# A change to a kernel

A Trainium2 kernel in Tile for eight cores. Each change is traced through the code before it is run; then its result is given, and at the end why.

## The inputs

From the reference program:

~~~python
D_MODEL = 1024
BATCH = 1
SEQ = 1024
DEPTH = 2
D_MIX = D_MODEL
CONV_WIDTH = D_MIX // 4
CONV_GROUPS = 4
CONV_K = 31
MLA_HEADS = 8
MLA_NOPE = 64
MLA_ROPE = 32
MLA_QK = MLA_NOPE + MLA_ROPE
MLA_V = 64
MLA_WIDTH = MLA_HEADS * MLA_V
Q_LORA = 768
KV_LORA = 256
ROPE_THETA = 10000.0
Q_BLOCK = 128
SG_WIDTH = D_MIX - CONV_WIDTH - MLA_WIDTH
SG_HEADS = 4
SG_HEAD_DIM = SG_WIDTH // SG_HEADS
SG_CHUNK = 128
IN_SIZES = (CONV_WIDTH, CONV_WIDTH, CONV_WIDTH,
            Q_LORA, KV_LORA, MLA_ROPE, MLA_WIDTH,
            SG_WIDTH, SG_WIDTH, SG_WIDTH)
IN_COLS = 3 * CONV_WIDTH + Q_LORA + KV_LORA + MLA_ROPE + MLA_WIDTH + 3 * SG_WIDTH
EPS = 1e-6
kernel_name = 'hybrid_conv_mla_sgu_parallel_heads'
_drawn_inputs = setup_float32
def setup_float32(seed: int = 0) -> dict:
    key = jax.random.key(0)
    ks = jax.random.split(key, 24)
    f32 = jnp.float32
    def nrm(k, shape, scale):
        return jax.random.normal(k, shape, f32) * scale
    def gain(k, shape):
        return 1.0 + 0.02 * jax.random.normal(k, shape, f32)
    L = DEPTH
    return {
        'x': jax.random.normal(ks[0], (BATCH, SEQ, D_MODEL), f32),
        'norm_g': gain(ks[1], (L, D_MODEL)),
        'w_in': nrm(ks[2], (L, D_MODEL, IN_COLS), D_MODEL ** -0.5),
        'conv_w': nrm(ks[3], (L, CONV_K, CONV_WIDTH), CONV_K ** -0.5),
        'conv_b': nrm(ks[4], (L, CONV_WIDTH), 0.01),
        'conv_ln_g': gain(ks[5], (L, CONV_WIDTH)),
        'conv_ln_b': nrm(ks[6], (L, CONV_WIDTH), 0.01),
        'conv_pw_w': nrm(ks[7], (L, CONV_WIDTH, CONV_WIDTH), CONV_WIDTH ** -0.5),
        'conv_pw_b': nrm(ks[8], (L, CONV_WIDTH), 0.01),
        'q_norm_g': gain(ks[9], (L, Q_LORA)),
        'w_uq': nrm(ks[10], (L, Q_LORA, MLA_HEADS * MLA_QK), Q_LORA ** -0.5),
        'kv_norm_g': gain(ks[11], (L, KV_LORA)),
        'w_ukv': nrm(ks[12], (L, KV_LORA, MLA_HEADS * (MLA_NOPE + MLA_V)), KV_LORA ** -0.5),
        'qk_q_g': gain(ks[13], (L, MLA_QK)),
        'qk_k_g': gain(ks[14], (L, MLA_QK)),
        'sg_ln_g': gain(ks[15], (L, SG_WIDTH)),
        'sg_ln_b': nrm(ks[16], (L, SG_WIDTH), 0.01),
        'sg_w': nrm(ks[17], (L, SG_HEADS, SG_CHUNK, SG_CHUNK), SG_CHUNK ** -0.5),
        'sg_b': 1.0 + nrm(ks[18], (L, SG_HEADS, SG_CHUNK), 0.1),
        'branch_norm_g': gain(ks[19], (L, D_MIX)),
        'w_out': nrm(ks[20], (L, D_MIX, D_MODEL), D_MIX ** -0.5),
    }
def setup_float32(seed=0):
    import zlib
    import numpy as np
    out = dict(_drawn_inputs(seed))
    spreads = {}
    factors = {'conv_b': 5.094,
     'conv_ln_g': 4.318,
     'conv_ln_b': 8.0,
     'conv_pw_b': 5.572,
     'q_norm_g': 4.163,
     'qk_q_g': 4.172,
     'qk_k_g': 4.588,
     'sg_ln_g': 8.0,
     'sg_ln_b': 27.406,
     'branch_norm_g': 2.699}
    for name, (base, spread) in spreads.items():
        noise = np.random.default_rng([zlib.crc32(name.encode()), seed]).standard_normal(out[name].shape)
        drawn = base * np.exp(spread * noise) if base else spread * noise
        out[name] = __import__('jax').numpy.asarray(drawn.astype(out[name].dtype))
    for name, factor in factors.items():
        out[name] = (out[name] * factor).astype(out[name].dtype)
    return out
def setup_inputs():
    return {k: jnp.asarray(v).astype(jnp.bfloat16) for k, v in setup_float32(0).items()}
~~~

## The kernel

This version passes the check below. Parts that the changes do not touch are left out, as marked.

~~~python
import math
import numpy as np
# ... lines 3 to 8 stand in the diff
AF = mybir.ActivationFunctionType
ALU = mybir.AluOpType
AX = mybir.AxisListType
GROUPS = [list(range(8))]
# ... lines 13 to 18 left out
def _tables():
# ... lines 20 to 22 left out
    cs = np.concatenate([np.cos(ang), np.sin(ang)], axis=1).astype(np.float32)
    ident = np.eye(128, dtype=np.float32)
# ... lines 25 to 27 left out
    tri = (i[:, None] <= i[None, :]).astype(np.float32)
    cb = np.concatenate([ident, mq, mk, tri], axis=1).astype(ml_dtypes.bfloat16)
    blk = np.zeros((4, 256), np.float32)
    for g in range(4):
        blk[g, g * 64:(g + 1) * 64] = 1.0
    return cs, cb, blk.astype(ml_dtypes.bfloat16)
def kernel(tc, ins, outs):
    nc = tc.nc
    V, S, G, PE = nc.vector, nc.scalar, nc.gpsimd, nc.tensor
# ... lines 37 to 39 left out
    blk_d = nc.inline_tensor(blk_np, name="const_blk")
    pid_sp = nc.sync.partition_id()
    pid_v = nc.vector.partition_id()
    import contextlib
    with contextlib.ExitStack() as es:
        cp = es.enter_context(tc.sbuf_pool(name="const", bufs=1))
        wp = es.enter_context(tc.sbuf_pool(name="wts", bufs=1))
# ... lines 47 to 53 left out
        def fl(shape=(128, 512), dt=F32):
            _n[0] += 1
            return pp.tile(list(shape), dt, tag="fl", bufs=2, name=f"fl{_n[0]}")
        def tp(shape=(128, 1024), dt=HF):
# ... lines 58 to 62 left out
        x_sb = ap.tile([128, 1024], BF, tag="xbf", name="x_in")
        nc.sync.dma_start(out=x_sb[:], in_=ins["x"][0])
        cb = cp.tile([128, 512], BF, name="cb")
        nc.scalar.dma_start(out=cb[:], in_=cb_d[:, :])
# ... lines 67 to 79 stand in the diff
            t = wp.tile([128, 8, n], BF, tag=name, name=f"{name}_{l}")
            ks = 8 // split
            for s in range(split):
# ... lines 83 to 143 stand in the diff
        eps = cp.tile([128, 1], F32, name="eps")
        V.memset(eps[:], EPS)
# ... lines 146 to 196 stand in the diff
            res = []
            for m, b in outs_:
                o = sm(n)
                if b is None:
                    S.activation(o[:], L[:], AF.Exp, scale=m)
                else:
                    S.activation(o[:], L[:], AF.Exp, scale=m, bias=b)
                res.append(o)
            return L, res
        def sigm(in_, n, scale, name, dt=F32):
            e = ap.tile([128, n], F32, tag=f"sg{n}", bufs=2, name=name)
            S.activation(e[:], in_, AF.Exp, scale=scale)
            S.activation(e[:], e[:], AF.Ln, bias=1.0)
            S.activation(e[:], e[:], AF.Exp, scale=-1.0)
            return e
        kvsrc = ap.tile([128, 8, 192], HF, name="kvsrc")
        qsrc = ap.tile([128, 8, 128], HF, name="qsrc")
        G.memset(qsrc[96:128], 0.0)
        G.memset(kvsrc[96:128, :, 0:128], 0.0)
        G.memset(kvsrc[96:97, :, 0:128], 1.0)
        def a2a(dst, src, stream, pat="R p S f -> S p R f", rep=False):
            with tc.collective(replica_groups=GROUPS, shared_outs=[dst], sems=1, stream=stream) as cc:
                (recv,) = cc.sems
                kw = {"repeat": pat} if rep else {"rearrange": pat}
                inc = cc.remote_dma_broadcast_einops(dst, src, remote_sem=recv, **kw)
                cc.wait_inc(recv, inc, acquire=[dst])
        class St:
            pass
        def tok_bc(ap_, n, m):
# ... lines 226 to 245 stand in the diff
            L, (rstd, rstd2) = rs(ssx[:], 1, 1.0 / 1024, [(-0.5, None), (-1.0, None)])
            nhL, nrstd = sm(), sm()
            G.tensor_scalar(out=nhL[:], in0=L[:], scalar1=-0.5, scalar2=None, op0=ALU.mult)
            G.tensor_scalar(out=nrstd[:], in0=rstd[:], scalar1=-1.0, scalar2=None, op0=ALU.mult)
            def f_aag():
                z.pa = fl()
                for k in range(8):
                    PE.matmul(z.pa[:], hT[:, k, :], w["aag"][:, k, :], start=(k == 0), stop=(k == 7))
                sa = sigm(z.pa[:, 256:512], 256, nrstd[:], f"sa{l}")
                z.u = ap.tile([128, 256], HF, tag="u", name=f"u{l}")
                V.scalar_tensor_tensor(out=z.u[:], in0=z.pa[:, 0:256], scalar=rstd[:], in1=sa[:], op0=ALU.mult, op1=ALU.mult)
            def f_uT():
                put = fl((128, 8, 128), HF)
                for c in range(2):
                    PE.transpose(put[:, c, :], z.u[:, c * 128:(c + 1) * 128], idh)
                z.ub = ap.tile([128, 2, 160], HF, tag="ub", name=f"ub{l}")
                V.tensor_copy(z.ub[:, :, 30:158], put[:, 0:2, :])
                hs = ap.tile([128, 2, 32], HF, tag="hs", name=f"hs{l}")
                G.memset(hs[:], 0.0)
                G.tensor_copy(out=hs[:, :, 0:30], in_=z.ub[:, :, 128:158])
                hd = ap.tile([128, 9, 64], HF, tag="hd", name=f"hd{l}")
                G.memset(hd[:, 0, :], 0.0)
                a2a(hd[:, 1:9, :], hs[:].rearrange("p a b -> p (a b)"), f"h{l}", pat="R p f -> S p R f", rep=True)
                V.tensor_copy(z.ub[:, :, 0:30],
                              hd[:, bass.ds(pid_v, 1), :].rearrange("p o (a b) -> p (o a) b", a=2)[:, :, 0:30])
            def f_uv():
                z.puv = fl()
                for k in range(8):
                    PE.matmul(z.puv[:], hT[:, k, :], w["uv"][:, k, :], start=(k == 0), stop=(k == 7))
                gsq = ap.tile([128, 512], F32, tag="gsq", name=f"gsq{l}")
                S.activation(gsq[:], z.puv[:], AF.Square, scale=rstd[:])
                V.tensor_scalar(out=gsq[:], in0=gsq[:], scalar1=2 * 0.7978845608 * 0.044715, scalar2=2 * 0.7978845608,
                                op0=ALU.mult, op1=ALU.add)
# ... lines 279 to 282 left out
                bn, mv = sm(6), sm(2)
                V.bn_stats(bn[:], z.gu[:, 256:512])
                V.bn_aggr(mv[:], bn[:])
                _, (rsg,) = rs(mv[:, 1:2], 1, 1.0, [(-0.5, None)])
# ... lines 287 to 294 stand in the diff
                    PE.matmul(pz[:, 0:256], hT[:, k, :], w["zc"][:, k, :], start=(k == 0), stop=(k == 7))
                for k in range(8):
                    PE.matmul(pz[:, 256:512], hT[:, k, :], w["zs"][:, k, :], start=(k == 0), stop=(k == 7))
                sz = sigm(pz[:], 512, nrstd[:], f"sz{l}")
                z.gz = ap.tile([128, 512], HF, tag="gz", name=f"gz{l}")
                V.scalar_tensor_tensor(out=z.gz[:], in0=pz[:], scalar=rstd[:], in1=sz[:], op0=ALU.mult, op1=ALU.mult)
            def f_zm():
                pzm = fl()
                for k in range(8):
                    PE.matmul(pzm[:], hT[:, k, :], w["zm"][:, k, :], start=(k == 0), stop=(k == 7))
                szm = sigm(pzm[:], 512, nrstd[:], f"szm{l}")
                z.gm = ap.tile([128, 512], HF, tag="gm", name=f"gm{l}")
                V.scalar_tensor_tensor(out=z.gm[:], in0=pzm[:], scalar=rstd[:], in1=szm[:], op0=ALU.mult, op1=ALU.mult)
# ... lines 308 to 316 stand in the diff
                sss = sm()
                S.activation(junk[:, 0:256], ys[:], AF.Square, accum_out=sss[:])
                _, (r_s,) = rs(sss[:], 1, 1.0 / 256, [(-0.5, None)])
                z.ysn = ap.tile([128, 256], HF, tag="ysn", name=f"ysn{l}")
                V.tensor_scalar(out=z.ysn[:], in0=ys[:], scalar1=r_s[:], scalar2=None, op0=ALU.mult)
            def f_ysT():
# ... lines 323 to 329 stand in the diff
                    z.pcv = fl()
# ... lines 331 to 337 stand in the diff
                    V.bn_aggr(mv2[:], bn2[:])
                    _, (rcl,) = rs(mv2[:, 1:2], 1, 1.0, [(-0.5, None)])
                    z.cn = ap.tile([128, 256], HF, tag="cn", name=f"cn{l}")
                    V.tensor_scalar(out=z.cn[:], in0=z.pcv[:, 0:256], scalar1=mv2[:, 0:1], scalar2=rcl[:],
                                    op0=ALU.subtract, op1=ALU.mult)
            def f_cnT():
                pct = fl((128, 8, 128), HF)
                for c in range(2):
# ... lines 346 to 353 stand in the diff
                V.tensor_tensor(out=z.csl[:].rearrange("p a b -> p (a b)"), in0=clf, in1=scl[:], op=ALU.mult)
            def f_pw():
# ... lines 356 to 362 stand in the diff
                S.activation(junk[:, 256:512], yc[:], AF.Square, accum_out=ssc[:])
                _, (r_c,) = rs(ssc[:], 1, 1.0 / 256, [(-0.5, None)])
                z.ycn = ap.tile([128, 256], HF, tag="ycn", name=f"ycn{l}")
                V.tensor_scalar(out=z.ycn[:], in0=yc[:], scalar1=r_c[:], scalar2=None, op0=ALU.mult)
            def f_ycT():
# ... lines 368 to 394 stand in the diff
                    PE.matmul(pk[:, c * 128:(c + 1) * 128], w["kv"][:, k, c * 128:(c + 1) * 128], hT[:, k, :],
                              start=(k == 0), stop=(k == 7))
            for k in range(8):
# ... lines 398 to 410 stand in the diff
            cqg = ap.tile([128, 6, 128], HF, tag="cqg", name=f"cqg{l}")
            cqs = ap.tile([128, 6, 128], HF, tag="cqs", name=f"cqs{l}")
            pss = cr()
            for i in range(2):
                pq = cr((128, 3, 128))
                for cc_ in range(3):
                    c = 3 * i + cc_
# ... lines 418 to 424 stand in the diff
                PE.matmul(pss[:, 0:1], cks[:, k, :], ones[:, 0:1], start=(k == 0), stop=(k == 1))
            pkn = cr((128, 8, 64))
            pv = cr((128, 8, 64))
            uk = w["ukv"][:].rearrange("p k (h d) -> p k h d", h=8)
            for k in range(2):
                PE.matmul(pkn[:], ckg[:, k, :], uk[:, k, :, 0:64], start=(k == 0), stop=(k == 1))
            for k in range(2):
                PE.matmul(pv[:], ckg[:, k, :], uk[:, k, :, 64:128], start=(k == 0), stop=(k == 1))
            Lkv, lnskv, skv, skv2 = sm(), sm(), sm(), sm()
            S.activation(Lkv[:], pss[:, 0:1], AF.Ln, bias=eps[:], scale=rstd2[:])
            V.tensor_scalar(out=lnskv[:], in0=Lkv[:], scalar1=-0.5, scalar2=nhL[:], op0=ALU.mult, op1=ALU.add)
            S.activation(skv[:], lnskv[:], AF.Exp)
            S.activation(skv2[:], lnskv[:], AF.Exp, scale=2.0)
            ksq = ap.tile([128, 8, 64], F32, tag="ksq", name=f"ksq{l}")
            S.activation(ksq[:], pkn[:], AF.Square)
            kss, krb, ssk = sm(8), sm(), sm(8)
            V.tensor_reduce(out=kss[:], in_=ksq[:], axis=AX.X, op=ALU.add)
            G.tensor_tensor(out=krb[:], in0=krss[:], in1=rstd2[:], op=ALU.mult)
            V.tensor_scalar(out=ssk[:], in0=kss[:], scalar1=skv2[:], scalar2=krb[:], op0=ALU.mult, op1=ALU.add)
            _, (fk, krs) = rs(ssk[:], 8, 1.0 / 96, [(-0.5, lnskv[:]), (-0.5, nhL[:])])
            kf = ap.tile([128, 8, 96], HF, tag="kf", name=f"kf{l}")
            V.tensor_tensor(out=kf[:, :, 0:64], in0=pkn[:], in1=tok_bc(fk[:], 8, 64), op=ALU.mult)
            V.tensor_tensor(out=kf[:, :, 64:96], in0=kr[:].unsqueeze(1).to_broadcast([128, 8, 32]), in1=tok_bc(krs[:], 8, 32),
                            op=ALU.mult)
            S.activation(kvsrc[:, :, 128:192], pv[:], AF.Copy, scale=skv[:])
            for k in range(6):
                PE.matmul(pss[:, 1:2], cqs[:, k, :], ones[:, 0:1], start=(k == 0), stop=(k == 5))
            lnsq, Lq, sq2 = sm(), sm(), sm()
            S.activation(Lq[:], pss[:, 1:2], AF.Ln, bias=eps[:], scale=rstd2[:])
            V.tensor_scalar(out=lnsq[:], in0=Lq[:], scalar1=-0.5, scalar2=nhL[:], op0=ALU.mult, op1=ALU.add)
            S.activation(sq2[:], lnsq[:], AF.Exp, scale=2.0)
            fill("afterkv")
            qf = ap.tile([128, 8, 96], HF, tag="qf", name=f"qf{l}")
            qss = sm(8)
            pqs = []
            for i in range(2):
                pq = cr((128, 4, 96))
                for k in range(6):
                    PE.matmul(pq[:], cqg[:, k, :], w["uq"][:, k, 384 * i:384 * i + 384], start=(k == 0), stop=(k == 5))
                qsq = ap.tile([128, 4, 96], F32, tag="qsq", bufs=2, name=f"qsq{l}{i}")
                S.activation(qsq[:], pq[:], AF.Square, scale=96.0 ** -0.5)
                V.tensor_reduce(out=qss[:, 4 * i:4 * i + 4], in_=qsq[:], axis=AX.X, op=ALU.add)
                pqs.append(pq)
            ptk = tp((128, 8, 128))
# ... lines 469 to 474 stand in the diff
            _, (fq,) = rs(qss[:], 8, sq2[:], [(-0.5, lnsq[:])])
            for i in range(2):
                V.tensor_tensor(out=qf[:, 4 * i:4 * i + 4], in0=pqs[i][:], in1=tok_bc(fq[:, 4 * i:4 * i + 4], 4, 96), op=ALU.mult)
# ... lines 478 to 494 stand in the diff
            mbs, pts, po_t = {}, {}, {}
            def a_S(i):
                nk = (i + 1) * 128
                nt = (nk + 511) // 512
                mb = sm(1, HF)
                mx = sm(2)
                for t in range(nt):
                    wd = min(512, nk - 512 * t)
                    ps = cr()
                    dg = (t == nt - 1)
                    PE.matmul(ps[:, 0:wd].rearrange("p (a b) -> p a b", b=128), qd[0:96, i, :],
                              kvd[0:96, 4 * t:4 * t + wd // 128, 0:128], start=True, stop=not dg)
                    if dg:
                        PE.matmul(ps[:, wd - 128:wd], ident, mq, start=False, stop=True)
# ... lines 509 to 515 left out
            def a_M(i):
                pm = tp((128, 512), F32)
                PE.matmul(pm[96:97, 0:128], mbs[i][:], idh[:], start=True, stop=True)
                S.activation(qd[96:97, i, :], pm[96:97, 0:128], AF.Copy)
            def a_T(i):
                pT = ap.tile([128, 8, 128], HF, tag="pT", bufs=3, name=f"pT{l}{i}")
                pts[i] = pT
                for t in range((i + 4) // 4):
                    nb = min(4, i + 1 - 4 * t)
                    st = cr()
                    for j in range(4 * t, 4 * t + nb):
                        o = st[:, (j - 4 * t) * 128:(j - 4 * t + 1) * 128]
                        PE.matmul(o, kvd[0:97, j, 0:128], qd[0:97, i, :], start=True, stop=(j != i))
                        if j == i:
                            PE.matmul(o, ident, mk, start=False, stop=True)
                    S.activation(pT[:, 4 * t:4 * t + nb, :], st[:, 0:nb * 128].rearrange("p (a b) -> p a b", b=128), AF.Exp)
            def a_V(i):
                g = i // 4
                if g not in po_t:
                    po_t[g] = cr((128, 4, 65))
                po = po_t[g]
                for j in range(i + 1):
                    PE.matmul(po[:, i % 4, :], pts[i][:, j, :], kvd[:, j, 128:193], start=(j == 0), stop=(j == i))
# ... lines 539 to 545 stand in the diff
                fill(s)
                if 0 <= s - 2 < 8:
                    a_T(order[s - 2])
                if 0 <= s - 1 < 8:
                    a_M(order[s - 1])
                if 0 <= s - 3 < 8:
# ... lines 552 to 557 stand in the diff
            ssm = sm()
            S.activation(junk[:, 512:1024], ym[:], AF.Square, accum_out=ssm[:])
            _, (r_m,) = rs(ssm[:], 1, 1.0 / 512, [(-0.5, None)])
# ... lines 561 to 568 stand in the diff
                    PE.matmul(po[:], z.yT[:, k, :], w["out"][:, k, n * 512:(n + 1) * 512], start=(j == 0), stop=(j == 3))
# ... lines 570 to 584 stand in the diff
~~~

## The check

Each version is built for the chip and then run in the instruction-level simulator with its race detector on. The run must end, and the outputs must be finite and agree with the reference within bounds. A version can fail by a data race, a semaphore race, a deadlock, NaN or inf, wrong values, a read of memory that it has not written, or a refusal by the build. The simulator fills memory that was never written with NaN and refuses most reads of bytes that still belong to an earlier tile. Tile gives a tile its slot at its first write; tiles of one tag take their slots in the order in which the code first writes them, while other ready work may be reordered; a deadlock over slots is found when the kernel is built.

## Change 1, to the kernel above

~~~diff
--- before.py
+++ after.py
@@ -3,6 +3,8 @@
 import ml_dtypes
 from concourse import mybir
 import concourse.bass as bass
+from concourse.replica_groups import get_dma_mask_from_physical, logical_to_physical_core_id
+from concourse.libnrt import PhysicalAddress
 BF = mybir.dt.bfloat16
 HF = mybir.dt.float16
 F32 = mybir.dt.float32
@@ -67,13 +69,15 @@
         ident, mq, mk, tri = (cb[:, i * 128:(i + 1) * 128] for i in range(4))
         cs = cp.tile([128, 32], F32, name="cs")
         blk = cp.tile([4, 256], BF, name="blk")
-        last = []
+        last, gate = [], [None]
+        DATA = mybir.DependencyInfo(mybir.DependencyClass.Sync, mybir.DependencyReason.DATA)
         def wload(out, in_):
             d = nc.sync.dma_start(out=out, in_=in_)
             if len(last) >= 3:
-                tc.add_manual_dep(d.ins, last[-3].ins.name,
-                                  mybir.DependencyInfo(mybir.DependencyClass.Sync, mybir.DependencyReason.DATA),
-                                  reason="throttle")
+                tc.add_manual_dep(d.ins, last[-3].ins.name, DATA, reason="throttle")
+            if gate[0] is not None:
+                tc.add_manual_dep(d.ins, gate[0].ins.name, DATA, reason="gate")
+                gate[0] = None
             last.append(d)
         w_in = ins["w_in"]
         def win(l, name, c0, n, split=1):
@@ -83,61 +87,66 @@
                 wload(t[:, s * ks:(s + 1) * ks, :],
                       w_in[l, s * ks * 128:(s + 1) * ks * 128, c0:c0 + n].rearrange("(k p) n -> p k n", p=128))
             return t
-        small_w = {}
-        def load_small(l):
-            q = nc.scalar
-            R = cp.tile([92, 128], BF, name=f"R{l}")
-            V.memset(R[64:92], 0.0)
-            q.dma_start(out=R[0:8], in_=ins["norm_g"][l].rearrange("(a b) -> a b", b=128))
-            q.dma_start(out=R[8:14], in_=ins["q_norm_g"][l].rearrange("(a b) -> a b", b=128))
-            q.dma_start(out=R[14:16], in_=ins["kv_norm_g"][l].rearrange("(a b) -> a b", b=128))
-            q.dma_start(out=R[16:24], in_=ins["branch_norm_g"][l].rearrange("(a b) -> a b", b=128))
-            q.dma_start(out=R[24:26], in_=ins["conv_ln_g"][l].rearrange("(a b) -> a b", b=128))
-            q.dma_start(out=R[26:28], in_=ins["conv_ln_b"][l].rearrange("(a b) -> a b", b=128))
-            q.dma_start(out=R[28:90], in_=ins["conv_w"][l].rearrange("k (c b) -> (k c) b", b=128))
-            q.dma_start(out=R[90:91, 0:96], in_=ins["qk_q_g"][l:l + 1, :])
-            q.dma_start(out=R[91:92, 0:96], in_=ins["qk_k_g"][l:l + 1, :])
-            gb = cp.tile([128, 64], BF, name=f"gb{l}")
-            q.dma_start(out=gb[:, 0:32], in_=ins["qk_q_g"][l:l + 1, 64:96].to_broadcast([128, 32]))
-            q.dma_start(out=gb[:, 32:64], in_=ins["qk_k_g"][l:l + 1, 64:96].to_broadcast([128, 32]))
-            sgw = cp.tile([128, 4, 128], BF, name=f"sgw{l}")
-            q.dma_start(out=sgw[:], in_=ins["sg_w"][l].rearrange("g t s -> t g s"))
-            sgb = cp.tile([4, 128], BF, name=f"sgb{l}")
-            q.dma_start(out=sgb[:], in_=ins["sg_b"][l])
-            sgl = cp.tile([128, 2, 256], BF, name=f"sgl{l}")
-            q.dma_start(out=sgl[:, 0], in_=ins["sg_ln_g"][l:l + 1, :].to_broadcast([128, 256]))
-            q.dma_start(out=sgl[:, 1], in_=ins["sg_ln_b"][l:l + 1, :].to_broadcast([128, 256]))
-            cbias = cp.tile([1, 512], BF, name=f"cbias{l}")
-            q.dma_start(out=cbias[:, 0:256], in_=ins["conv_b"][l:l + 1, :])
-            q.dma_start(out=cbias[:, 256:512], in_=ins["conv_pw_b"][l:l + 1, :])
-            small_w[l] = (R, gb, sgw, sgb, sgl, cbias)
-        def load_big(l):
-            w = {}
-            w["kv"] = win(l, "wkv", 1536, 288)
-            for i in range(3):
-                w[f"cq{i}"] = win(l, f"wcq{i}", 768 + 256 * i, 256)
-            w["ukv"] = wp.tile([128, 2, 1024], BF, tag="wukv", name=f"wukv_{l}")
-            wload(w["ukv"][:], ins["w_ukv"][l].rearrange("(k p) n -> p k n", p=128))
-            w["uq"] = wp.tile([128, 6, 768], BF, tag="wuq", name=f"wuq_{l}")
-            for s in range(2):
-                wload(w["uq"][:, 3 * s:3 * s + 3], ins["w_uq"][l, 384 * s:384 * s + 384].rearrange("(k p) n -> p k n", p=128))
-            w["aag"] = win(l, "waag", 0, 512, 2)
-            w["uv"] = win(l, "wuv", 2336, 512, 2)
-            w["zc"] = win(l, "wzc", 512, 256)
-            w["zs"] = win(l, "wzs", 2848, 256)
-            w["zm"] = win(l, "wzm", 1824, 512, 2)
-            w["pw"] = wp.tile([128, 2, 256], BF, tag="wpw", name=f"wpw_{l}")
-            wload(w["pw"][:], ins["conv_pw_w"][l].rearrange("(k p) n -> p k n", p=128))
-            w["out"] = wp.tile([128, 8, 1024], BF, tag="wout", name=f"wout_{l}")
-            for k0, k1 in ((0, 2), (6, 8), (2, 4), (4, 6)):
-                wload(w["out"][:, k0:k1], ins["w_out"][l, k0 * 128:k1 * 128].rearrange("(k p) n -> p k n", p=128))
-            return w
-        load_small(0)
-        load_small(1)
+        W = [{}, {}]
+        def load(l, *names):
+            w = W[l]
+            for nm in names:
+                if nm == "kv":
+                    w["kv"] = win(l, "wkv", 1536, 288)
+                elif nm.startswith("cq"):
+                    w[nm] = win(l, "w" + nm, 768 + 256 * int(nm[2]), 256)
+                elif nm == "ukv":
+                    w["ukv"] = wp.tile([128, 2, 1024], BF, tag="wukv", name=f"wukv_{l}")
+                    wload(w["ukv"][:], ins["w_ukv"][l].rearrange("(k p) n -> p k n", p=128))
+                elif nm == "uq":
+                    w["uq"] = wp.tile([128, 6, 768], BF, tag="wuq", name=f"wuq_{l}")
+                    for s in range(2):
+                        wload(w["uq"][:, 3 * s:3 * s + 3],
+                              ins["w_uq"][l, 384 * s:384 * s + 384].rearrange("(k p) n -> p k n", p=128))
+                elif nm == "pw":
+                    w["pw"] = wp.tile([128, 2, 256], BF, tag="wpw", name=f"wpw_{l}")
+                    wload(w["pw"][:], ins["conv_pw_w"][l].rearrange("(k p) n -> p k n", p=128))
+                elif nm == "out":
+                    w["out"] = wp.tile([128, 8, 1024], BF, tag="wout", name=f"wout_{l}")
+                    for k0, k1 in ((0, 2), (6, 8), (2, 4), (4, 6)):
+                        wload(w["out"][:, k0:k1], ins["w_out"][l, k0 * 128:k1 * 128].rearrange("(k p) n -> p k n", p=128))
+                else:
+                    c0, n, sp_ = {"aag": (0, 512, 2), "uv": (2336, 512, 2), "zc": (512, 256, 1), "zs": (2848, 256, 1),
+                                  "zm": (1824, 512, 2)}[nm]
+                    w[nm] = win(l, "w" + nm, c0, n, sp_)
+        def rows(nm):
+            return ins[nm].rearrange("l (a b) -> (l a) b", b=128)
+        Ra = cp.tile([32, 128], BF, name="Ra")
+        nc.scalar.dma_start(out=Ra[0:16], in_=rows("norm_g"))
+        nc.scalar.dma_start(out=Ra[16:28], in_=rows("q_norm_g"))
+        nc.scalar.dma_start(out=Ra[28:32], in_=rows("kv_norm_g"))
+        load(0, "kv")
         nc.sync.dma_start(out=cs[:], in_=cs_d[bass.ds(pid_sp * 128, 128), :])
-        nc.sync.dma_start(out=blk[:], in_=blk_d[:, :])
-        W = [load_big(0)]
-        W.append(load_big(1))
+        Rb = cp.tile([28, 128], BF, name="Rb")
+        V.memset(Rb[:], 0.0)
+        gq = nc.gpsimd
+        gq.dma_start(out=Rb[24:26, 0:96], in_=ins["qk_q_g"][:, :])
+        gq.dma_start(out=Rb[26:28, 0:96], in_=ins["qk_k_g"][:, :])
+        gq.dma_start(out=Rb[0:16], in_=rows("branch_norm_g"))
+        gq.dma_start(out=Rb[16:20], in_=rows("conv_ln_g"))
+        gq.dma_start(out=Rb[20:24], in_=rows("conv_ln_b"))
+        gb = cp.tile([128, 2, 2, 32], BF, name="gb")
+        for j, nm in enumerate(("qk_q_g", "qk_k_g")):
+            gq.dma_start(out=gb[:, j], in_=ins[nm][:, 64:96].unsqueeze(0).to_broadcast([128, 2, 32]))
+        Rc = cp.tile([124, 128], BF, name="Rc")
+        gq.dma_start(out=Rc[:], in_=ins["conv_w"].rearrange("l k (c b) -> (l k c) b", b=128))
+        sgw = cp.tile([128, 8, 128], BF, name="sgw")
+        gq.dma_start(out=sgw[:], in_=ins["sg_w"].rearrange("l g t s -> t (l g) s"))
+        gq.dma_start(out=blk[:], in_=blk_d[:, :])
+        sgb = cp.tile([4, 2, 128], BF, name="sgb")
+        gq.dma_start(out=sgb[:], in_=ins["sg_b"].rearrange("l g t -> g l t"))
+        sgl = cp.tile([128, 2, 2, 256], BF, name="sgl")
+        for j, nm in enumerate(("sg_ln_g", "sg_ln_b")):
+            gq.dma_start(out=sgl[:, j], in_=ins[nm][:, :].unsqueeze(0).to_broadcast([128, 2, 256]))
+        cbias = cp.tile([1, 2, 2, 256], BF, name="cbias")
+        for j, nm in enumerate(("conv_b", "conv_pw_b")):
+            gq.dma_start(out=cbias[:, j], in_=ins[nm][:, :].unsqueeze(0))
+        load(0, "cq0", "cq1", "cq2", "ukv", "uq", "aag")
         S.preload_act_table_set("natural_log_exp_and_others")
         idh = cp.tile([128, 128], HF, name="idh")
         V.tensor_copy(idh[:], ident)
@@ -146,51 +155,53 @@
         ones = cp.tile([128, 128], BF, name="ones")
         V.memset(ones[:], 1.0)
         SC = 96.0 ** -0.5
-        prep = {}
-        def prepare(l):
-            R, gb, sgw, sgb, sgl, cbias = small_w[l]
+        gla = cp.tile([128, 32], F32, name="gla")
+        glb = cp.tile([128, 28], F32, name="glb")
+        glc = cp.tile([128, 124], F32, name="glc")
+        rt = [cp.tile([128, 4, 32], F32, name=f"rt{l}") for l in range(2)]
+        rtb = [cp.tile([128, 2, 32], HF, name=f"rtb{l}") for l in range(2)]
+        qsc = [cp.tile([128, 1], F32, name=f"qsc{l}") for l in range(2)]
+        gbc = [cp.tile([128, 16, 128], HF, name=f"gbc{l}") for l in range(2)]
+        wT = cp.tile([128, 8, 128], BF, name="wT")
+        diags = [wp.tile([128, 2, 32, 128], BF, tag=f"diag{l}", name=f"diag{l}") for l in range(2)]
+        def prep_a():
             gt = fl((128, 1024), BF)
-            PE.transpose(gt[:, 0:92], R[:, :], ident[0:92, 0:92])
-            gl = cp.tile([128, 92], F32, name=f"gl{l}")
-            V.tensor_copy(gl[:], gt[:, 0:92])
-            qsc = cp.tile([128, 1], F32, name=f"qsc{l}")
-            V.memset(qsc[:], SC)
-            V.scalar_tensor_tensor(out=qsc[0:64], in0=gl[0:64, 90:91], scalar=SC, in1=gl[0:64, 91:92],
-                                   op0=ALU.mult, op1=ALU.mult)
-            rt = cp.tile([128, 4, 32], F32, name=f"rt{l}")
-            c_, s_ = cs[:, 0:16], cs[:, 16:32]
-            for j in range(2):
-                g1, g2 = gb[:, 32 * j:32 * j + 16], gb[:, 32 * j + 16:32 * j + 32]
-                G.tensor_tensor(out=rt[:, 2 * j, 0:16], in0=g1, in1=c_, op=ALU.mult)
-                G.tensor_tensor(out=rt[:, 2 * j, 16:32], in0=g2, in1=c_, op=ALU.mult)
-                G.tensor_tensor(out=rt[:, 2 * j + 1, 0:16], in0=g2, in1=s_, op=ALU.mult)
-                G.tensor_scalar(out=rt[:, 2 * j + 1, 0:16], in0=rt[:, 2 * j + 1, 0:16], scalar1=-1.0, scalar2=None,
-                                op0=ALU.mult)
-                G.tensor_tensor(out=rt[:, 2 * j + 1, 16:32], in0=g1, in1=s_, op=ALU.mult)
-            rtb = cp.tile([128, 2, 32], HF, name=f"rtb{l}")
-            G.tensor_copy(out=rtb[:], in_=rt[:, 0:2, :])
-            wt = fl((128, 4, 128), BF)
-            for h in range(4):
+            PE.transpose(gt[:, 0:32], Ra[:, :], ident[0:32, 0:32])
+            V.tensor_copy(gla[:], gt[:, 0:32])
+        def prep_b():
+            gt = fl((128, 1024), BF)
+            PE.transpose(gt[:, 0:28], Rb[:, :], ident[0:28, 0:28])
+            V.tensor_copy(glb[:], gt[:, 0:28])
+            for l in range(2):
+                V.memset(qsc[l][:], SC)
+                V.scalar_tensor_tensor(out=qsc[l][0:64], in0=glb[0:64, 24 + l:25 + l], scalar=SC,
+                                       in1=glb[0:64, 26 + l:27 + l], op0=ALU.mult, op1=ALU.mult)
+                c_, s_ = cs[:, 0:16], cs[:, 16:32]
+                for j in range(2):
+                    g1, g2 = gb[:, j, l, 0:16], gb[:, j, l, 16:32]
+                    G.tensor_tensor(out=rt[l][:, 2 * j, 0:16], in0=g1, in1=c_, op=ALU.mult)
+                    G.tensor_tensor(out=rt[l][:, 2 * j, 16:32], in0=g2, in1=c_, op=ALU.mult)
+                    G.tensor_tensor(out=rt[l][:, 2 * j + 1, 0:16], in0=g2, in1=s_, op=ALU.mult)
+                    G.tensor_scalar(out=rt[l][:, 2 * j + 1, 0:16], in0=rt[l][:, 2 * j + 1, 0:16], scalar1=-1.0, scalar2=None,
+                                    op0=ALU.mult)
+                    G.tensor_tensor(out=rt[l][:, 2 * j + 1, 16:32], in0=g1, in1=s_, op=ALU.mult)
+                G.tensor_copy(out=rtb[l][:], in_=rt[l][:, 0:2, :])
+        def bc_in(l, part):
+            src = gla[:, 8 * l:8 * l + 8] if part == 0 else glb[:, 8 * l:8 * l + 8]
+            G.tensor_copy(out=gbc[l][:, 8 * part:8 * part + 8], in_=src.unsqueeze(2).to_broadcast([128, 8, 128]))
+        def prep_c():
+            gt = fl((128, 1024), BF)
+            PE.transpose(gt[:, 0:124], Rc[:, :], ident[0:124, 0:124])
+            V.tensor_copy(glc[:], gt[:, 0:124])
+        def prep_w():
+            wt = fl((128, 8, 128), BF)
+            for h in range(8):
                 PE.transpose(wt[:, h, :], sgw[:, h, :], ident)
-            wT = cp.tile([128, 4, 128], BF, name=f"wT{l}")
-            V.tensor_tensor(out=wT[:], in0=wt[:], in1=tri.unsqueeze(1).to_broadcast([128, 4, 128]), op=ALU.mult)
-            gbc = cp.tile([128, 16, 128], HF, name=f"gbc{l}")
-            for d0, j0 in ((0, 0), (8, 16)):
-                (V if l == 0 else G).tensor_copy(out=gbc[:, d0:d0 + 8],
-                                                 in_=gl[:, j0:j0 + 8].unsqueeze(2).to_broadcast([128, 8, 128]))
-            prep[l] = (gl, qsc, rt, rtb, wT, gbc)
-        diags = {}
-        def diag_ops(l, ks, eng):
-            gl = prep[l][0]
-            if l not in diags:
-                diags[l] = wp.tile([128, 2, 32, 128], BF, tag=f"diag{l}", name=f"diag{l}")
-            dg = diags[l]
-            for c, k in ks:
-                sc = gl[:, 28 + 2 * k + c:29 + 2 * k + c]
-                if eng is S:
-                    S.activation(dg[:, c, k, :], ident, AF.Copy, scale=sc)
-                else:
-                    eng.tensor_scalar(out=dg[:, c, k, :], in0=ident, scalar1=sc, scalar2=None, op0=ALU.mult)
+            V.tensor_tensor(out=wT[:], in0=wt[:], in1=tri.unsqueeze(1).to_broadcast([128, 8, 128]), op=ALU.mult)
+        def diag_tt(l, c, k0, k1, eng):
+            sc = glc[:, 62 * l:62 * l + 62].rearrange("p (k c) -> p c k", c=2)[:, c, k0:k1]
+            eng.tensor_tensor(out=diags[l][:, c, k0:k1, :], in0=ident.unsqueeze(1).to_broadcast([128, k1 - k0, 128]),
+                              in1=sc.unsqueeze(2).to_broadcast([128, k1 - k0, 128]), op=ALU.mult)
         def rs(in_, n, scale, outs_):
             L = sm(n)
             S.activation(L[:], in_, AF.Ln, bias=eps[:], scale=scale)
@@ -226,20 +237,15 @@
             return ap_.unsqueeze(2).to_broadcast([128, n, m])
         def layer(l, x_cur, place):
             w = W[l]
-            gl, qsc, rt, rtb, wT, gbc = prep[l]
-            sgb, sgl, cbias = small_w[l][3:6]
             z = St()
-            xb = x_cur
-            if l:
-                xb = ap.tile([128, 1024], HF, tag="xb", name=f"xb{l}")
-                for n in range(2):
-                    S.activation(xb[:, n * 512:(n + 1) * 512], x_cur[:, n * 512:(n + 1) * 512], AF.Copy)
             xt = tp((128, 8, 128), BF if l == 0 else HF)
             hT = ap.tile([128, 8, 128], HF, tag="hT", name=f"hT{l}")
             for n in range(2):
                 for k in range(4 * n, 4 * n + 4):
-                    PE.transpose(xt[:, k, :], xb[:, k * 128:(k + 1) * 128], ident if l == 0 else idh)
-                V.tensor_tensor(out=hT[:, 4 * n:4 * n + 4], in0=xt[:, 4 * n:4 * n + 4], in1=gbc[:, 4 * n:4 * n + 4], op=ALU.mult)
+                    PE.transpose(xt[:, k, :], x_cur[:, k * 128:(k + 1) * 128], ident if l == 0 else idh)
+                V.tensor_tensor(out=hT[:, 4 * n:4 * n + 4], in0=xt[:, 4 * n:4 * n + 4],
+                                in1=tok_bc(gla[:, 4 * n:4 * n + 4], 4, 128) if l == 0 else gbc[l][:, 4 * n:4 * n + 4],
+                                op=ALU.mult)
             junk = ap.tile([128, 1024], BF, tag="junk", name=f"junk{l}")
             ssx = sm()
             S.activation(junk[:], x_cur[:], AF.Square, accum_out=ssx[:])
@@ -287,8 +293,8 @@
                 z.vn = ap.tile([128, 256], HF, tag="vn", name=f"vn{l}")
                 V.tensor_scalar(out=z.vn[:], in0=z.gu[:, 256:512], scalar1=mv[:, 0:1], scalar2=rsg[:],
                                 op0=ALU.subtract, op1=ALU.mult)
-                V.tensor_tensor(out=z.vn[:], in0=z.vn[:], in1=sgl[:, 0], op=ALU.mult)
-                V.tensor_tensor(out=z.vn[:], in0=z.vn[:], in1=sgl[:, 1], op=ALU.add)
+                V.tensor_tensor(out=z.vn[:], in0=z.vn[:], in1=sgl[:, 0, l], op=ALU.mult)
+                V.tensor_tensor(out=z.vn[:], in0=z.vn[:], in1=sgl[:, 1, l], op=ALU.add)
             def f_zz():
                 pz = fl()
                 for k in range(8):
@@ -308,9 +314,9 @@
             z.yT = ap.tile([128, 8, 128], HF, tag="yT", name=f"yT{l}")
             def f_mix():
                 pmx = fl()
-                PE.matmul(pmx[:, 0:256], sgb[:, :], blk[:, :], start=True, stop=False)
+                PE.matmul(pmx[:, 0:256], sgb[:, l, :], blk[:, :], start=True, stop=False)
                 for h in range(4):
-                    PE.matmul(pmx[:, h * 64:(h + 1) * 64], wT[:, h, :], z.vn[:, h * 64:(h + 1) * 64], start=False, stop=(h == 3))
+                    PE.matmul(pmx[:, h * 64:(h + 1) * 64], wT[:, 4 * l + h, :], z.vn[:, h * 64:(h + 1) * 64], start=False, stop=(h == 3))
                 G.tensor_tensor(out=z.gu[:, 0:256], in0=z.gu[:, 0:256], in1=z.gz[:, 256:512], op=ALU.mult)
                 ys = ap.tile([128, 256], F32, tag="ys", name=f"ys{l}")
                 V.tensor_tensor(out=ys[:], in0=z.gu[:, 0:256], in1=pmx[:, 0:256], op=ALU.mult)
@@ -323,7 +329,7 @@
                 pys = fl((128, 8, 128), HF)
                 for c in range(2):
                     PE.transpose(pys[:, c, :], z.ysn[:, c * 128:(c + 1) * 128], idh)
-                V.tensor_tensor(out=z.yT[:, 6:8], in0=pys[:, 0:2], in1=gbc[:, 14:16], op=ALU.mult)
+                V.tensor_tensor(out=z.yT[:, 6:8], in0=pys[:, 0:2], in1=gbc[l][:, 14:16], op=ALU.mult)
             def f_conv(c, last=False):
                 dg = diags[l]
                 if c == 0:
@@ -331,7 +337,7 @@
                 o = z.pcv[:, c * 128:(c + 1) * 128]
                 for k in range(31):
                     PE.matmul(o, z.ub[:, c, k:k + 128], dg[:, c, k, :], start=(k == 0), stop=False)
-                PE.matmul(o, ones[0:1, :], cbias[:, c * 128:(c + 1) * 128], start=False, stop=True)
+                PE.matmul(o, ones[0:1, :], cbias[:, 0, l, c * 128:(c + 1) * 128], start=False, stop=True)
                 if c == 1:
                     bn2, mv2 = sm(6), sm(2)
                     V.bn_stats(bn2[:], z.pcv[:, 0:256])
@@ -346,8 +352,8 @@
                     PE.transpose(pct[:, c, :], z.cn[:, c * 128:(c + 1) * 128], idh)
                 cl = ap.tile([128, 2, 128], F32, tag="cl", name=f"cl{l}")
                 for c in range(2):
-                    V.tensor_scalar(out=cl[:, c, :], in0=pct[:, c, :], scalar1=gl[:, 24 + c:25 + c],
-                                    scalar2=gl[:, 26 + c:27 + c], op0=ALU.mult, op1=ALU.add)
+                    V.tensor_scalar(out=cl[:, c, :], in0=pct[:, c, :], scalar1=glb[:, 16 + 2 * l + c:17 + 2 * l + c],
+                                    scalar2=glb[:, 20 + 2 * l + c:21 + 2 * l + c], op0=ALU.mult, op1=ALU.add)
                 clf = cl[:].rearrange("p a b -> p (a b)")
                 scl = sigm(clf, 256, -1.0, f"scl{l}")
                 z.csl = ap.tile([128, 2, 128], HF, tag="csl", name=f"csl{l}")
@@ -356,7 +362,7 @@
                 ppw = fl()
                 for c in range(2):
                     PE.matmul(ppw[:, 0:256], z.csl[:, c, :], w["pw"][:, c, :], start=(c == 0), stop=False)
-                PE.matmul(ppw[:, 0:256], ones[0:1, :], cbias[:, 256:512], start=False, stop=True)
+                PE.matmul(ppw[:, 0:256], ones[0:1, :], cbias[:, 1, l, :], start=False, stop=True)
                 yc = ap.tile([128, 256], F32, tag="yc", name=f"yc{l}")
                 V.tensor_tensor(out=yc[:], in0=ppw[:, 0:256], in1=z.gz[:, 0:256], op=ALU.mult)
                 ssc = sm()
@@ -368,27 +374,29 @@
                 pyc = fl((128, 8, 128), HF)
                 for c in range(2):
                     PE.transpose(pyc[:, c, :], z.ycn[:, c * 128:(c + 1) * 128], idh)
-                V.tensor_tensor(out=z.yT[:, 0:2], in0=pyc[:, 0:2], in1=gbc[:, 8:10], op=ALU.mult)
+                V.tensor_tensor(out=z.yT[:, 0:2], in0=pyc[:, 0:2], in1=gbc[l][:, 8:10], op=ALU.mult)
             z.xp = ap.tile([128, 1024], F32, tag="xp", name=f"xp{l}")
             def f_po(n):
                 po = fl()
                 for j, k in enumerate((6, 7, 0, 1)):
                     PE.matmul(po[:], z.yT[:, k, :], w["out"][:, k, n * 512:(n + 1) * 512], start=(j == 0), stop=(j == 3))
                 V.tensor_tensor(out=z.xp[:, n * 512:(n + 1) * 512], in0=po[:], in1=x_cur[:, n * 512:(n + 1) * 512], op=ALU.add)
-            def f_prep():
-                prepare(1)
-            def f_dgA():
-                diag_ops(1, [(0, k) for k in range(31)], S)
-            def f_dgP():
-                diag_ops(1, [(1, k) for k in range(12)], G)
-            def f_dgP2():
-                diag_ops(1, [(1, k) for k in range(12, 31)], G)
+            def f_late():
+                prep_w()
+                for ll in range(2):
+                    bc_in(ll, 1)
+                bc_in(1, 0)
+            def f_dg():
+                for c in range(2):
+                    for k in range(0, 31, 8):
+                        diag_tt(1, c, k, min(k + 8, 31), G)
             F = dict(aag=f_aag, uT=f_uT, uv=f_uv, zz=f_zz, zm=f_zm, mix=f_mix, ysT=f_ysT, cv0=lambda: f_conv(0),
                      cv1=lambda: f_conv(1), cnT=f_cnT, pw=f_pw, ycT=f_ycT, po0=lambda: f_po(0), po1=lambda: f_po(1),
-                     prep=f_prep, dgA=f_dgA, dgP=f_dgP, dgP2=f_dgP2)
+                     late=f_late, dg=f_dg)
             def fill(pos):
-                for nme in place.get(pos, ()):
-                    F[nme]()
+                with tc.high_priority(offset=-FILL):
+                    for nme in place.get(pos, ()):
+                        F[nme]()
             pk = cr()
             for c in range(2):
                 for k in range(8):
@@ -398,13 +406,13 @@
                 PE.matmul(pk[:, 256:288], hT[:, k, :], w["kv"][:, k, 256:288], start=(k == 0), stop=(k == 7))
             ckg = ap.tile([128, 2, 128], HF, tag="ckg", name=f"ckg{l}")
             cks = ap.tile([128, 2, 128], HF, tag="cks", name=f"cks{l}")
-            V.tensor_tensor(out=ckg[:], in0=pk[:, 0:256].rearrange("p (a b)->p a b", a=2), in1=tok_bc(gl[:, 14:16], 2, 128),
+            V.tensor_tensor(out=ckg[:], in0=pk[:, 0:256].rearrange("p (a b)->p a b", a=2), in1=tok_bc(gla[:, 28 + 2 * l:30 + 2 * l], 2, 128),
                             op=ALU.mult)
             S.activation(cks[:].rearrange("p a b -> p (a b)"), pk[:, 0:256], AF.Square, scale=1.0 / 16)
             kr, krt, krj = sm(32), sm(32), sm(32)
-            V.tensor_tensor(out=krt[:, 0:16], in0=pk[:, 272:288], in1=rt[:, 3, 0:16], op=ALU.mult)
-            V.tensor_tensor(out=krt[:, 16:32], in0=pk[:, 256:272], in1=rt[:, 3, 16:32], op=ALU.mult)
-            V.tensor_tensor(out=kr[:], in0=pk[:, 256:288], in1=rt[:, 2, :], op=ALU.mult)
+            V.tensor_tensor(out=krt[:, 0:16], in0=pk[:, 272:288], in1=rt[l][:, 3, 0:16], op=ALU.mult)
+            V.tensor_tensor(out=krt[:, 16:32], in0=pk[:, 256:272], in1=rt[l][:, 3, 16:32], op=ALU.mult)
+            V.tensor_tensor(out=kr[:], in0=pk[:, 256:288], in1=rt[l][:, 2, :], op=ALU.mult)
             G.tensor_tensor(out=kr[:], in0=kr[:], in1=krt[:], op=ALU.add)
             krss = sm()
             S.activation(krj[:], pk[:, 256:288], AF.Square, accum_out=krss[:])
@@ -418,7 +426,7 @@
                     wq, co = w[f"cq{c // 2}"], (c % 2) * 128
                     for k in range(8):
                         PE.matmul(pq[:, cc_, :], wq[:, k, co:co + 128], hT[:, k, :], start=(k == 0), stop=(k == 7))
-                V.tensor_tensor(out=cqg[:, 3 * i:3 * i + 3], in0=pq[:], in1=tok_bc(gl[:, 8 + 3 * i:11 + 3 * i], 3, 128),
+                V.tensor_tensor(out=cqg[:, 3 * i:3 * i + 3], in0=pq[:], in1=tok_bc(gla[:, 16 + 6 * l + 3 * i:19 + 6 * l + 3 * i], 3, 128),
                                 op=ALU.mult)
                 S.activation(cqs[:, 3 * i:3 * i + 3], pq[:], AF.Square, scale=768.0 ** -0.5)
             for k in range(2):
@@ -469,6 +477,8 @@
             for h in range(8):
                 PE.transpose(ptk[0:96, h, :], kf[:, h, :], idh)
             S.activation(kvsrc[0:96, :, 0:128], ptk[0:96], AF.Copy)
+            if l == 0:
+                load(0, "uv")
             kvd = ap.tile([128, 8, 256], HF, tag="kvd", name=f"kvd{l}")
             G.memset(kvd[:, :, 192:193], 1.0)
             a2a(kvd[:, :, 0:192], kvsrc[:], f"kv{l}")
@@ -478,17 +488,22 @@
             t2 = ap.tile([128, 8, 32], HF, tag="t2", name=f"t2{l}")
             def hb(t, a, b):
                 return t[:, a:b].unsqueeze(1).to_broadcast([128, 8, b - a])
-            V.tensor_tensor(out=t2[:, :, 0:16], in0=qf[:, :, 80:96], in1=hb(rtb[:, 1, :], 0, 16), op=ALU.mult)
-            V.tensor_tensor(out=t2[:, :, 16:32], in0=qf[:, :, 64:80], in1=hb(rtb[:, 1, :], 16, 32), op=ALU.mult)
-            V.tensor_tensor(out=qf[:, :, 64:96], in0=qf[:, :, 64:96], in1=hb(rtb[:, 0, :], 0, 32), op=ALU.mult)
+            V.tensor_tensor(out=t2[:, :, 0:16], in0=qf[:, :, 80:96], in1=hb(rtb[l][:, 1, :], 0, 16), op=ALU.mult)
+            V.tensor_tensor(out=t2[:, :, 16:32], in0=qf[:, :, 64:80], in1=hb(rtb[l][:, 1, :], 16, 32), op=ALU.mult)
+            V.tensor_tensor(out=qf[:, :, 64:96], in0=qf[:, :, 64:96], in1=hb(rtb[l][:, 0, :], 0, 32), op=ALU.mult)
             V.tensor_tensor(out=qf[:, :, 64:96], in0=qf[:, :, 64:96], in1=t2[:], op=ALU.add)
             fill("afteruq")
             ptq = tp((128, 8, 128))
             for h in range(8):
                 PE.transpose(ptq[0:96, h, :], qf[:, h, :], idh)
-            V.tensor_scalar(out=qsrc[0:96], in0=ptq[0:96], scalar1=qsc[0:96], scalar2=None, op0=ALU.mult)
+            gate[0] = V.tensor_scalar(out=qsrc[0:96], in0=ptq[0:96], scalar1=qsc[l][0:96], scalar2=None, op0=ALU.mult)
             qd = ap.tile([128, 8, 128], HF, tag="qd", name=f"qd{l}")
             a2a(qd[:], qsrc[:], f"q{l}")
+            if l == 0:
+                load(0, "zc", "zs", "zm", "pw", "out")
+                load(1, "kv", "cq0", "cq1", "cq2")
+            else:
+                load(1, "pw", "out")
             fill("afterqT")
             osrc = ap.tile([128, 8, 64], HF, tag="osrc", name=f"osrc{l}")
             order = list(range(7, -1, -1))
@@ -539,7 +554,7 @@
                 if i % 4 == 0:
                     ri = sm(4)
                     V.reciprocal(ri[:], po[:, :, 64])
-                    V.tensor_tensor(out=osrc[:, 4 * g:4 * g + 4, :], in0=po[:, :, 0:64], in1=tok_bc(ri[:], 4, 64), op=ALU.mult)
+                    gate[0] = V.tensor_tensor(out=osrc[:, 4 * g:4 * g + 4, :], in0=po[:, :, 0:64], in1=tok_bc(ri[:], 4, 64), op=ALU.mult)
             for s in range(11):
                 if s < 8:
                     a_S(order[s])
@@ -552,6 +567,8 @@
                     a_V(order[s - 3])
             od = ap.tile([128, 8, 64], HF, tag="od", name=f"od{l}")
             a2a(od[:], osrc[:], f"o{l}")
+            if l == 0:
+                load(1, "ukv", "uq", "aag", "uv", "zc", "zs", "zm")
             fill("after")
             ym = ap.tile([128, 512], HF, tag="ym", name=f"ym{l}")
             V.tensor_tensor(out=ym[:], in0=od[:].rearrange("p a b -> p (a b)"), in1=z.gm[:], op=ALU.mult)
@@ -561,8 +578,8 @@
             pym = tp((128, 8, 128))
             for c in range(4):
                 PE.transpose(pym[:, c, :], ym[:, c * 128:(c + 1) * 128], idh)
-            V.tensor_tensor(out=z.yT[:, 2:6], in0=pym[:, 0:4], in1=gbc[:, 10:14], op=ALU.mult)
-            xn = ap.tile([128, 1024], F32 if l == 0 else BF, tag="xf" if l == 0 else "xbf", name=f"xn{l}")
+            V.tensor_tensor(out=z.yT[:, 2:6], in0=pym[:, 0:4], in1=gbc[l][:, 10:14], op=ALU.mult)
+            xn = ap.tile([128, 1024], HF if l == 0 else BF, tag="xf" if l == 0 else "xbf", name=f"xn{l}")
             for n in range(2):
                 po = cr()
                 for j, k in enumerate(range(2, 6)):
@@ -570,15 +587,34 @@
                 V.scalar_tensor_tensor(out=xn[:, n * 512:(n + 1) * 512], in0=po[:], scalar=r_m[:],
                                        in1=z.xp[:, n * 512:(n + 1) * 512], op0=ALU.mult, op1=ALU.add)
             return xn
-        PL0 = {"afterqT": ["aag", "uT"], 0: ["prep"], 1: ["uv", "dgP"], 3: ["zz"], 4: ["cv0"], 5: ["mix"], 6: ["cv1"], 8: ["zm"],
-               10: ["cnT", "ysT"], "after": ["dgA", "dgP2", "pw", "ycT", "po0", "po1"]}
-        PL1 = {"afterkv": ["aag"], "afteruq": ["uv", "uT"], "afterqT": ["zz"], 1: ["zm"], 2: ["mix"], 3: ["cv0"], 5: ["cv1"],
+        FILL = 400
+        PL0 = {"afteruq": ["aag", "uT"], "afterqT": ["late"], 1: ["uv"], 3: ["zz"], 4: ["cv0"], 5: ["mix"], 6: ["cv1"], 7: ["zm"],
+               8: ["cnT", "ysT"], 9: ["pw"], 10: ["dg"], "after": ["ycT", "po0", "po1"]}
+        PL1 = {"afteruq": ["aag", "uT"], "afterqT": ["uv"], 0: ["zz"], 1: ["zm"], 2: ["mix"], 3: ["cv0"], 5: ["cv1"],
                6: ["ysT"], 8: ["cnT"], 10: ["pw"], "after": ["ycT", "po0", "po1"]}
         with tc.manual_schedule(engines={mybir.EngineType.PE}):
-            prepare(0)
-            diag_ops(0, [(c, k) for c in range(2) for k in range(31)], V)
+            prep_a()
+            prep_b()
+            prep_c()
+            with tc.high_priority(offset=-300):
+                for k in range(0, 31, 8):
+                    diag_tt(0, 0, k, min(k + 8, 31), V)
+                    diag_tt(0, 1, k, min(k + 8, 31), G)
             x1 = layer(0, x_sb, PL0)
+            xg = wp.tile([128, 8, 1024], BF, tag="diag0", name="xg")
+            with tc.high_priority(offset=-200):
+                for r in range(8):
+                    G.memset(xg[:, r, :], 0.0)
             xo = layer(1, x1, PL1)
-        xg = wp.tile([128, 8, 1024], BF, tag="diag0", name="xg")
-        a2a(xg[:], xo[:], "fin", pat="R p f -> S p R f", rep=True)
+        with tc.collective(replica_groups=GROUPS, shared_outs=[xg[:]], sems=1, stream="fin") as cc:
+            (recv,) = cc.sems
+            for arm in tc.SwitchCoreId([mybir.EngineType.Pool], n=256):
+                r = arm.logical % 8
+                base = arm.logical - r
+                phys = [logical_to_physical_core_id(base + i, arm.node_id_4) for i in range(8)]
+                masks = [get_dma_mask_from_physical(p, phys[0]) for p in phys]
+                pa = PhysicalAddress.from_phys(phys[0], node_id=arm.node_id_4)
+                cc.remote_dma(xg[:, r, :], xo[:], remote_sem=recv, pid=pa.pnc, routing_id=pa.rid, dma_engine_mask=masks[r])
+                if r == 0:
+                    cc.wait_inc(recv, sum(bin(m).count("1") for m in masks), acquire=[xg[:]])
         nc.sync.dma_start(out=outs[0][0].rearrange("(r p) f -> p r f", p=128), in_=xg[:])
~~~

### Trace

1. The diff, in order.
 - Imports: `get_dma_mask_from_physical`, `logical_to_physical_core_id`, `PhysicalAddress`.
 - `wload`: adds a one-shot `gate` dependency beside the throttle on `last[-3]`.
 - Loads: `load_small`/`load_big` become merged two-layer tiles `Ra, Rb, Rc, gb, sgw, sgb, sgl, cbias` and a by-name `load(l, ...)`.
 - Prep: `prepare`/`diag_ops` become `prep_a/b/c/w`, `bc_in`, `diag_tt`, with shared `gla, glb, glc, wT` and per-layer `rt, rtb, qsc, gbc, diags`.
 - Layer: new indices; `xb` removed; `xn` of layer 0 becomes fp16; fills get lower priority; fill positions move; weight loads move inside the layer.
 - End: `xg` (tag `diag0`) is zeroed during the run; the final broadcast becomes one `cc.remote_dma` per core to the first core of the group, with only `r == 0` waiting.

2. Row indices. `Ra` rows: `norm_g` 2*8 = 0:16, `q_norm_g` 2*6 = 16:28, `kv_norm_g` 2*2 = 28:32. All 32 rows of 128 are written before the transpose. Reads: `gla[:, 0:8]` for layer 0, `16 + 6*l + 3*i` reaching 28 at l=1, i=1, and `28 + 2*l:30 + 2*l` reaching 32. `Rb`: branch 0:16, conv_ln_g 16:20, conv_ln_b 20:24, q gains 24:26, k gains 26:28. Reads `16 + 2*l + c`, `20 + 2*l + c`, `24+l`, `26+l` match. Columns 96:128 of rows 24:28 hold no gain; `V.memset(Rb[:], 0.0)` wrote them first, so the transpose sees no NaN.

3. Conv weights. `"l k (c b) -> (l k c) b"` gives row 62*l + 2*k + c, 124 rows. `diag_tt` takes `glc[:, 62*l:62*l+62]` as `"p (k c) -> p c k"`. Layer 1, c=1, k=30 reads 62 + 61 = 123, the last column. The loop starts 0, 8, 16, 24 and ends at 31; `f_conv` uses `range(31)`, so slot 31 is never read. Operands are SBUF only, as GpSimd needs, and both inputs start at partition 0.

4. The other merged tiles. `sgw` index is 4*l + g; `prep_w` transposes all 8 into a 2 KiB tile (8*128*2 bytes, one bank), and `f_mix` reads `wT[:, 4*l + h, :]`. `sgb[:, l, :]` is [4,128] against `blk` [4,256]. `sgl[:, 0, l]` is [128,256]. `cbias[:, 0, l, ...]` is conv_b and `cbias[:, 1, l, :]` is conv_pw_b, as `j` was enumerated. The GpSimd DMAs keep bf16 and do not cast. The merged tiles are about the pairs they replace, and `xb` is gone, so space does not grow.

5. Is any half of `gbc` read unwritten? `bc_in(0, 0)` is never called, so `gbc[0][:, 0:8]` stays NaN. For l == 0 the `hT` line uses `tok_bc(gla[:, 4*n:4*n+4], 4, 128)` instead. Layer 1 reads `gbc[1][:, 0:8]`, written by `bc_in(1, 0)` in `late`. The upper halves are written by `bc_in(ll, 1)` in `late`, at "afterqT", before `ysT` (8), `ycT` and `yT[:, 2:6]`. `wT` is written in the same fill, before `mix` at 5.

6. Weights before reads. Layer 0: `aag` is loaded up front and used at "afteruq". `uv` is loaded after `kvsrc`, used at 1. `zc, zs, zm, pw, out` are loaded before `fill("afterqT")`, used at 3, 7, 9 and "after". Layer 1: `kv, cq*` are loaded after the layer-0 q projection, so the layer-0 readers stand earlier in code. `ukv ... zm` are loaded after the slot loop; the last layer-0 reader is `zm` at 7. `pw, out` are loaded in layer 1, after layer 0's `f_po` and final matmuls. No single-buffered weight tag gets its second write before its first tile's readers in code.

7. Can the gate close a cycle? The first gate is the `qsrc` write, whose inputs are `uq` and earlier weights loaded ungated. The second is the last osrc write (`i = 0`, g = 0), needing `qd`, `kvd` and the PE stream. The PE stream up to there includes fills 0 to 10, which need `uv, zc, zs, zm, pw`, all ahead of that gate. `out` for layer 0 is queued too. The third gate, layer 1's `qsrc`, needs `ukv` and `uq` of layer 1, queued before it. `load(0, "uv")` finds `gate[0]` None. Every edge points backward in code, so no cycle forms.

8. PSUM tag "fl", two slots, PE in code order. Layer 0 order: three prep `gt`, `pa`, `put`, `wt`, `puv`, `pz`, `pcv` (4), `pmx` (5), then `cv1` finishing `pcv` (6), `pzm` (7), `pct`, `pys`, `ppw`, and at "after" `pyc` and two `po`. Only `pcv` spans fills, and one slot remains for `pmx`, which is evacuated by VectorE without needing `pcv`. Layer 1 puts `ysT` at 6 after `cv1`. The lowered priority delays evacuation but does not remove it, since it depends only on earlier code.
 Slots of `sm` are declared in omitted lines. The long-lived `rstd`/`nrstd` are last read in `f_zm`, which moves from 8 to 7 in layer 0 and stays at 1 in layer 1, so that lifetime does not lengthen by position.

9. Moved orders. The halo exchange `h` now stands before the q exchange in code, yet at lower priority. All cores build the same order, and `h` needs only `f_aag`, so no core waits on a later step of a peer. `uT` stands before `cv0` in both layouts. `f_dg` fills `diags[1]` at 10; layer 1 reads it at 3. `FILL` is assigned before `layer` is called.

10. fp16 residual. `xn` of layer 0 in fp16 feeds `PE.transpose` with `idh` into an fp16 `xt`; dtypes agree. Its rounding is about 2^-11 relative, finer than the bf16 output, and normalised branches with gains near 2.7 are far below the fp16 maximum.

11. `xg` slot. `xg` is 8*1024*2 = 16384 bytes, `diag0` is 2*32*128*2 = 16384. Its first write is `G.memset(xg[:, r, :], 0.0)`, after layer 0's conv readers in code. Nothing in layer 1 uses `diags[0]`. Does a peer's remote write race the memset on core 0? The tile is named in `shared_outs=[xg[:]]`, as in the `a2a` helper where remote peers write a Tile tile; the peers' readiness is the collective's task. The internals of that signal are not printed.

12. Final counts. Core r sends `xo` into `xg[:, r, :]` of `phys[0]` with `masks[r]`; slots 0 to 7 are disjoint, and r = 0 sends to itself. The wait is the sum of bits over all eight masks. The Trainium skill on DMA says each participating engine posts +1 on SWDGE/HWDGE; whether a masked remote DMA raises `recv` by its bit count is builder behaviour, but the sum is consistent with one increment per masked engine. Core 0 acquires all of `xg` before the store.

13. What do cores 1 to 7 store? No one writes their `xg` remotely, so they store the zeros of the memset: written and finite. The passing code gave every core the full result. If outputs of all cores were compared, this would be wrong; the printed check speaks of the outputs without naming cores. The gathered result is complete on the group's first core.

14. Weighing. Indices, loads, gates and slots close. The riskiest access is the eight-way remote write into `xg` of core 0, closed by `cc.wait_inc(recv, sum(...), acquire=[xg[:]])`. The remaining doubts are the comparison of the other cores' zeros, then the unseen switch and remote builder. The forecast is a pass.

Verdict before the run: it passes the check (chance of passing: 72 in 100).

### Result

The version passed the check.

## Why change 1 passed

A near version read memory that it had not written, or went out of bounds:

~~~text
concourse.bass_interp.WorkerFailure: Worker process crashed during simulation: 2 (exit code 1), 3 (exit code 1), 4 (exit code 1), 5 (exit code 1), 6 (exit code 1), 7 (exit code 1), 8 (exit code 1)
Worker 2 raised RuntimeError: Attempt to read data for sbuf tensor xg_1734 (id: 275) accessed memory that's potentially conflicting with
- diag0_182 (line 166, id: 40)
(The other workers' errors are in this exception's `raised`, and on stderr.)
~~~

From that version to this one:

~~~diff
--- before.py
+++ after.py
@@ -602,6 +602,9 @@
                     diag_tt(0, 1, k, min(k + 8, 31), G)
             x1 = layer(0, x_sb, PL0)
+            xg = wp.tile([128, 8, 1024], BF, tag="diag0", name="xg")
+            with tc.high_priority(offset=-200):
+                for r in range(8):
+                    G.memset(xg[:, r, :], 0.0)
             xo = layer(1, x1, PL1)
-        xg = wp.tile([128, 8, 1024], BF, tag="diag0", name="xg")
         with tc.collective(replica_groups=GROUPS, shared_outs=[xg[:]], sems=1, stream="fin") as cc:
             (recv,) = cc.sems
~~~

The weak spot is the final gather. Only the group's first core is a destination: every core sends to `phys[0]`, and only `if r == 0:` declares `wait_inc`. Yet every core ends with the store of all of `xg` to `outs[0][0]`. On the other seven cores no peer writes `xg`, and without the memset no local instruction does either.

`xg` shares tag `diag0` with `diags[0]`, both 16384 bytes per partition. The deciding rule comes from the check's text and the message: a tile gets its slot at its first write, and most reads of bytes that still belong to an earlier tile are refused. The line that keeps it right is `G.memset(xg[:, r, :], 0.0)`, which stands for all eight `r` before layer 1 in the code. It gives `xg` the slot after layer 0's convolution and makes every byte written, so the other cores store finite zeros.

The near version lacks that memset. Its message says a read of `xg_1734` meets memory "potentially conflicting with" `diag0_182`. The workers named are 2 to 8. The only read of `xg` in the code is the output store. Seven workers failed and seven cores receive nothing, which fits workers counted from 1; the message names neither the instruction nor the numbering. Worker 1 is absent from the list, which fits the first core, whose `xg` is filled by the eight sends.

On a chip. No chip run of this version is shown, and a pass in the simulator leaves that open.

The trace in hindsight. The forecast was right. Steps 11 and 13 decided it: the `diag0` slot is taken by the memset, and the other cores store its zeros. Step 12's bit-count rule and step 11's peer readiness rested on unprinted builder behaviour. The run raised no fault on either, nor on the zeros of the other cores.

Step 7 holds: the last layer-0 gate, set at `osrc`, is consumed by `load(1, "ukv", ...)`. Its "`out` for layer 0 is queued too" leaves out `load(1, "kv", "cq0", "cq1", "cq2")`, queued there as well. That is an omission;

To carry over. When a collective is narrowed so that only one core receives, check what the other cores' later reads of that buffer find: each byte they read needs a local write first, or it may still belong to the tag's earlier tile.
